# A change to a kernel

A Trainium2 kernel in Tile. Each change is traced through the code before it is run; then its result is given, and at the end why.

## The reference

~~~python
import jax, jax.numpy as jnp
from jax import lax
import numpy as np
D_MODEL = 1024
BATCH = 1
SEQ = 2048
DEPTH = 1
MIX_WIDTH = D_MODEL
CONV_WIDTH = MIX_WIDTH // 2
SGU_WIDTH = MIX_WIDTH - CONV_WIDTH
HEAD_DIM = 64
CONV_HEADS = CONV_WIDTH // HEAD_DIM
SGU_HEADS = SGU_WIDTH // HEAD_DIM
CONV_K = 3
CHUNK = 128
IN_COLS = 3 * CONV_WIDTH + 2 * SGU_WIDTH
D_FF = ((8 * D_MODEL // 3 + 255) // 256) * 256
N_MOD = 6
EPS = 1e-6
kernel_name = "hybrid_shortconv_chunked_sgu_adaln"
def rmsnorm(x, g):
    xf = x.astype(jnp.float32)
    xf = xf * lax.rsqrt(jnp.mean(xf * xf, axis=-1, keepdims=True) + EPS)
    return xf.astype(x.dtype) * g
def short_conv_mixer(bg, cg, h, conv_w):
    z = cg * h
    zp = jnp.pad(z, ((0, 0), (CONV_K - 1, 0), (0, 0)))
    s = z.shape[1]
    conv = sum(conv_w[k] * zp[:, k:k + s, :] for k in range(CONV_K))
    return bg * conv
def chunked_sgu_mixer(u, v, v_norm, w_s, b_s):
    bsz, s, _ = u.shape
    n_chunks = s // CHUNK
    v = rmsnorm(v, v_norm)
    vc = v.reshape(bsz, n_chunks, CHUNK, SGU_HEADS, HEAD_DIM)
    mask = jnp.tril(jnp.ones((CHUNK, CHUNK), dtype=w_s.dtype))
    ws = w_s * mask[None]
    mixed = jnp.einsum('hij,bcjhd->bcihd', ws, vc)
    mixed = mixed + jnp.transpose(b_s)[None, None, :, :, None]
    return u * mixed.reshape(bsz, s, SGU_WIDTH)
def setup_inputs(seed: int = 0) -> dict:
    key = jax.random.key(seed)
    ks = jax.random.split(key, 20)
    f32 = jnp.float32
    nrm = lambda k, shape, scale: jax.random.normal(k, shape, f32) * scale
    gain = lambda k, shape: 1.0 + 0.02 * jax.random.normal(k, shape, f32)
    return {
        "x": nrm(ks[0], (BATCH, SEQ, D_MODEL), 1.0),
        "c": nrm(ks[1], (BATCH, D_MODEL), 1.0),
        "w_mod": nrm(ks[2], (DEPTH, D_MODEL, N_MOD * D_MODEL), D_MODEL ** -0.5),
        "b_mod": nrm(ks[3], (DEPTH, N_MOD * D_MODEL), 0.01),
        "norm_mix": gain(ks[4], (DEPTH, D_MODEL)),
        "w_in": nrm(ks[5], (DEPTH, D_MODEL, IN_COLS), D_MODEL ** -0.5),
        "conv_w": nrm(ks[6], (DEPTH, CONV_K, CONV_WIDTH), CONV_K ** -0.5),
        "v_norm": gain(ks[7], (DEPTH, SGU_WIDTH)),
        "w_s": nrm(ks[8], (DEPTH, SGU_HEADS, CHUNK, CHUNK), CHUNK ** -0.5),
        "b_s": gain(ks[9], (DEPTH, SGU_HEADS, CHUNK)),
        "out_norm_a": gain(ks[10], (DEPTH, CONV_WIDTH)),
        "out_norm_b": gain(ks[11], (DEPTH, SGU_WIDTH)),
        "w_out": nrm(ks[12], (DEPTH, MIX_WIDTH, D_MODEL), MIX_WIDTH ** -0.5),
        "norm_ffn": gain(ks[13], (DEPTH, D_MODEL)),
        "w_up": nrm(ks[14], (DEPTH, D_MODEL, 2 * D_FF), D_MODEL ** -0.5),
        "w_down": nrm(ks[15], (DEPTH, D_FF, D_MODEL), D_FF ** -0.5),
        "norm_final": gain(ks[16], (D_MODEL,)),
    }
def reference(x, c, w_mod, b_mod, norm_mix, w_in, conv_w, v_norm, w_s, b_s,
              out_norm_a, out_norm_b, w_out, norm_ffn, w_up, w_down, norm_final):
    c_act = jax.nn.silu(c)
    for l in range(DEPTH):
        mod = c_act @ w_mod[l] + b_mod[l]
        sh_m, sc_m, g_m, sh_f, sc_f, g_f = [m[:, None, :] for m in jnp.split(mod, N_MOD, axis=-1)]
        h = rmsnorm(x, norm_mix[l]) * (1.0 + sc_m) + sh_m
        proj = h @ w_in[l]
        bg, cg, hc, u, v = jnp.split(
            proj, np.cumsum([CONV_WIDTH, CONV_WIDTH, CONV_WIDTH, SGU_WIDTH])[:4].tolist(), axis=-1)
        y_a = short_conv_mixer(bg, cg, hc, conv_w[l])
        y_b = chunked_sgu_mixer(jax.nn.gelu(u), jax.nn.gelu(v), v_norm[l], w_s[l], b_s[l])
        y_mix = jnp.concatenate([rmsnorm(y_a, out_norm_a[l]), rmsnorm(y_b, out_norm_b[l])], axis=-1)
        x = x + g_m * (y_mix @ w_out[l])
        h = rmsnorm(x, norm_ffn[l]) * (1.0 + sc_f) + sh_f
        gate, up = jnp.split(h @ w_up[l], 2, axis=-1)
        x = x + g_f * ((jax.nn.silu(gate) * up) @ w_down[l])
    return rmsnorm(x, norm_final)
_first_inputs = setup_inputs
def setup_inputs(seed=0):
    import zlib
    import numpy as np
    out = dict(_first_inputs(seed))
    spreads = {}
    factors = {'b_mod': 3.433,
     'norm_mix': 3.884,
     'v_norm': 8.0,
     'b_s': 8.0,
     'out_norm_a': 7.032,
     'out_norm_b': 7.067,
     'norm_ffn': 4.388,
     'norm_final': 2.906}
    for name, (base, spread) in spreads.items():
        noise = np.random.default_rng([zlib.crc32(name.encode()), seed]).standard_normal(out[name].shape)
        drawn = base * np.exp(spread * noise) if base else spread * noise
        out[name] = __import__('jax').numpy.asarray(drawn.astype(out[name].dtype))
    for name, factor in factors.items():
        out[name] = (out[name] * factor).astype(out[name].dtype)
    return out
_narrow_inputs = setup_inputs
def setup_inputs(seed=0):
    out = dict(_narrow_inputs(seed))
    wider = {'v_norm': 6.12, 'b_s': 4.27, 'out_norm_a': 3.33, 'out_norm_b': 3.36, 'norm_final': 3.24}
    for name, times in wider.items():
        mean = out[name].mean()
        out[name] = (mean + times * (out[name] - mean)).astype(out[name].dtype)
    return out
_drawn_inputs = setup_inputs
def setup_inputs(seed=0):
    import zlib
    import numpy as np
    out = dict(_drawn_inputs(seed))
    spreads = {}
    factors = {}
    for name, (base, spread) in spreads.items():
        noise = np.random.default_rng([zlib.crc32(name.encode()), seed]).standard_normal(out[name].shape)
        drawn = base * np.exp(spread * noise) if base else spread * noise
        out[name] = __import__('jax').numpy.asarray(drawn.astype(out[name].dtype))
    for name, factor in factors.items():
        out[name] = (out[name] * factor).astype(out[name].dtype)
    return out
~~~

## The kernel

This version passes the check below. Parts that the changes do not touch are left out, as marked.

~~~python
from contextlib import ExitStack, nullcontext
import concourse.bass as bass
import concourse.tile as tile
from concourse import mybir
from concourse.masks import make_identity
from concourse._compat import with_exitstack
F32 = mybir.dt.float32
F32R = mybir.dt.float32r
AF = mybir.ActivationFunctionType
ALU = mybir.AluOpType
P = 128
S = 2048
D = 1024
CW = 512
FF = 2816
HD = 64
NH = 8
Q = 512
NQ = S // Q
NB = 2
QB = NQ // NB
KT = D // P
CT = CW // P
NJ = FF // P
NPR = NJ // 2
EPS = 1e-6
HS = 0.375 ** 0.2
V_NMIX, V_NFFN, V_NFIN, V_ONA, V_ONB, V_CW, V_BMOD, V_BS = 0, 8, 16, 24, 28, 32, 44, 92
NVEC = 100
U_CONV, U_V, U_U, U_OUT, U_FF = 0, 12, 16, 20, 28
NU = U_FF + 3 * NJ
LEFT = {"P1": "A11", "P2": "A12", "P3": "S4", "P4": "A22", "P5": "S1", "P6": "S2", "P7": "S3"}
RIGHT = {"P1": "B11", "P2": "B21", "P3": "B22", "P4": "T4", "P5": "T1", "P6": "T2", "P7": "T3"}
RIGHTS = tuple(RIGHT.values())
# ... lines 35 to 47 left out
):
    nc = tc.nc
    const = ctx.enter_context(tc.tile_pool(name="const", bufs=1))
    pool = ctx.enter_context(tc.tile_pool(name="pool", bufs=1))
    psum = ctx.enter_context(tc.tile_pool(name="psum", bufs=8, space=bass.MemoryType.PSUM))
    gd = [{n: tc.dram_tile([P, NB, Q], F32, name=f"gd_{p}_{n}") for n in RIGHTS} for p in range(NPR)]
    sd = [tc.dram_tile([P, 4, 512], F32, name=f"sd_{p}") for p in range(NPR)]
    hd = [{n: tc.dram_tile([P, 4, Q], F32, name=f"hd_{b}_{n}") for n in RIGHTS} for b in range(NB)]
    xd = [[tc.dram_tile([P, 4, Q], F32, name=f"xd_{b}_{k}") for k in range(4)] for b in range(NB)]
    rd = [[tc.dram_tile([P, Q], F32, name=f"rd_{b}_{i}") for i in range(QB)] for b in range(NB)]
    def ps_tile(name):
        return psum.tile([P, Q], F32, tag="ps", name=name)
    def panel(name, shape, dt=F32R):
        return pool.tile(shape, dt, tag="panel", name=name, bufs=14)
    def xslot(name, shape, dt=F32):
        return pool.tile(shape, dt, tag="x", name=name, bufs=4)
    def wslot(name):
        return pool.tile([P, 2, 512], F32R, tag="w", name=name, bufs=6)
    def rawslot(name):
        return pool.tile([P, 1024], F32, tag="raw", name=name, bufs=4)
    def tmx(name):
        return pool.tile([P, Q + 2], F32, tag="t", name=name, bufs=17)
    def tmp(name):
        return tmx(name)[:, :Q]
    vec = const.tile([P, NVEC], F32, name="vec")
    ones_d = const.tile([P, P], F32, name="ones_d")
    nc.vector.memset(ones_d, 1.0 / D)
    ones_c = const.tile([P, P], F32, name="ones_c")
    nc.vector.memset(ones_c, 1.0 / CW)
    eps_t = const.tile([P, 1], F32, name="eps_t")
    nc.vector.memset(eps_t, EPS * HS ** -2)
    ident = const.tile([P, P], F32, name="ident")
    make_identity(nc, ident)
    mod = const.tile([P, 48], F32, name="mod")
    gain = const.tile([P, 2, KT], F32, name="gain")
    halo = const.tile([P, CT, 2], F32, name="halo")
    nc.vector.memset(halo, 0.0)
    vn_b = const.tile([P, CW], F32, name="vn_b")
    def vcol(i):
        return vec[:, i:i + 1]
    def gcol(dt):
        return mod[:, 40 + dt:41 + dt]
    def rsqrt_into(r, ms, n):
        nc.scalar.activation(r, ms, AF.Abs_reciprocal_sqrt, bias=eps_t, scale=HS ** -2)
        y = tmp("y")[:, :n]
        a = tmp("a")[:, :n]
        nc.vector.tensor_mul(y, r, r)
        nc.vector.scalar_tensor_tensor(out=y, in0=ms, scalar=EPS, in1=y, op0=ALU.add, op1=ALU.mult)
        nc.vector.scalar_tensor_tensor(
            out=a, in0=y, scalar=-10.0 / 3.0 * HS ** 2, in1=y, op0=ALU.add, op1=ALU.mult
        )
        nc.vector.scalar_tensor_tensor(out=r, in0=a, scalar=5.0 * HS ** 4, in1=r, op0=ALU.add, op1=ALU.mult)
    def square_into(acc, src, first, add=None):
        if first:
            square = nc.scalar.activation(acc, src, AF.Square)
        else:
            sq = tmp("sq")[:, :src.shape[-1]]
            square = nc.scalar.activation(sq, src, AF.Square)
            (add or nc.vector).tensor_add(acc, acc, sq)
        return square.ins
    def rms_finish(ms, n, name):
        r = tmp(f"R_{name}")[:, :n]
        rsqrt_into(r, ms, n)
        return r
    def rms_rows(sums, ones, name, ms=None):
        n = sums[0].shape[-1]
        ms = (ms or ps_tile(f"ms_{name}"))[:, :n]
        for k, s in enumerate(sums):
            nc.tensor.matmul(ms, ones, s, start=k == 0, stop=k == len(sums) - 1)
        return rms_finish(ms, n, name)
    def split(dst, src, sub=None):
        nc.scalar.copy(dst[:, 0, :], src)
        (sub or nc.vector).tensor_sub(dst[:, 1, :], src, dst[:, 0, :].bitcast(F32))
    last = {}
    def load_raw(u, name):
        raw = rawslot(f"raw_{name}")
        last["load"] = nc.sync.dma_start(raw, wts[u]).ins
        return raw
    def halves(u, name, slot=None):
        raw = load_raw(u, name)
        out = []
        for k in range(2):
            w = (slot or wslot)(f"w_{name}_{k}")
            split(w, raw[:, k * 512:k * 512 + 512])
            out.append(w)
        return out
    def mm3(ps, l_hi, l_lo, r_hi, r_lo, start, stop, onto=False):
        nc.tensor.matmul(ps, l_hi, r_hi, start=start, stop=False, skip_group_check=onto)
        nc.tensor.matmul(ps, l_hi, r_lo, start=False, stop=False, skip_group_check=onto)
        nc.tensor.matmul(ps, l_lo, r_hi, start=False, stop=stop, skip_group_check=onto)
    def project(ps, ws, hq, kts=range(KT)):
        for kt in kts:
            w = ws[kt // 4]
            ksl = slice(kt % 4 * P, kt % 4 * P + P)
            mm3(ps, w[:, 0, ksl], w[:, 1, ksl], hq[kt][:, 0, :], hq[kt][:, 1, :], kt == 0, kt == KT - 1)
    cw = xslot("cw", [P, 2, D])
    cb = cw[:, 0, :]
    def add_bias(t):
        nc.vector.tensor_add(mod[:, t:t + 1], mod[:, t:t + 1], vcol(V_BMOD + t))
    def modulation(t, w):
        nc.vector.scalar_tensor_tensor(
            out=w, in0=w, scalar=1.0, in1=cb, op0=ALU.mult, op1=ALU.mult, accum_out=mod[:, t:t + 1]
        )
        add_bias(t)
    def gains(i, g0, kt):
        nc.vector.scalar_tensor_tensor(
            out=gain[:, i, kt:kt + 1], in0=mod[:, 24 * i + 8 + kt:24 * i + 9 + kt], scalar=1.0,
            in1=vcol(g0 + kt), op0=ALU.add, op1=ALU.mult,
        )
    todo = list(range(16, 48))
    def more_modulation(n):
        for _ in range(min(n, len(todo))):
            t = todo.pop(0)
            raw = rawslot(f"wm_{t}")
            nc.sync.dma_start(raw, wmodT[t - 16])
            modulation(t, raw)
            if 32 <= t < 40:
                gains(1, V_NFFN, t - 32)
    def scaled(dst, src, r, i, kt):
        nc.vector.scalar_tensor_tensor(
            out=dst, in0=src, scalar=gain[:, i, kt:kt + 1], in1=r, op0=ALU.mult, op1=ALU.mult
        )
    def shifted(h, u, i, kt):
        sh = mod[:, 24 * i + kt:24 * i + kt + 1]
        nc.scalar.activation(h[:, 0, :], u, AF.Identity, bias=sh)
        nc.vector.scalar_tensor_tensor(
            out=h[:, 1, :], in0=u, scalar=sh, in1=h[:, 0, :].bitcast(F32), op0=ALU.add, op1=ALU.subtract
        )
    def load_x(q):
        xs = []
        for kt in range(KT):
            xt = tmx(f"xin_{q}_{kt}")[:, :Q]
            nc.sync.dma_start(xt, xT[q, :, kt, :])
            xs.append(xt)
        return xs
    def x_squares(q, xs, add=None):
        acc = tmp(f"acc_sx_{q}")
        for kt in range(KT):
            square_into(acc, xs[kt], kt == 0, add)
        return acc
    def hi_lo_views(name, n):
        out = []
        for k in range(n // 2):
            t = panel(f"{name}_{k}", [P, 2, 2, Q])
            out += [t[:, 0], t[:, 1]]
        return out
    class Inputs:
        def __init__(self, q):
            self.q, self.h, self.t = q, [], None
        def add(self, src, r, kt, busy=False):
# ... lines 198 to 210 left out
    class Conv:
        def __init__(self, b):
            self.b = b
            self.ya = None
            self.begun = set()
        def gate(self, ct, i, cg, hc, bg):
            b = self.b
            if self.ya is None:
# ... lines 219 to 237 left out
        def normalise(self, i):
            r = rms_rows([self.acc[i]], ones_c, f"a{self.b}_{i}")
            for ct in range(CT):
                nc.vector.tensor_mul(self.ya[i][:, ct, :], self.ya[i][:, ct, :], r)
        def split(self, i):
            views = hi_lo_views(f"ya_{self.b}_{i}", CT)
            for ct in range(CT):
                scaled_split(views[ct], self.ya[i][:, ct, :], vcol(V_ONA + ct))
            return views
    def scaled_split(h, src, col):
        nc.scalar.mul(h[:, 0, :], src, col)
        nc.vector.scalar_tensor_tensor(
            out=h[:, 1, :], in0=src, scalar=col, in1=h[:, 0, :].bitcast(F32), op0=ALU.mult, op1=ALU.subtract
        )
    def token_rms(t, name):
        n = Q // P
        ms = pool.tile([P, n], F32, tag="ms", name=f"ms_{name}", bufs=1)
        for c in range(n):
            sq = tmp(f"sq_{name}")
            nc.scalar.activation(sq, t[:, c, :], AF.Square, accum_out=ms[:, c:c + 1])
        nc.vector.tensor_scalar_mul(ms, ms, 1.0 / CW)
        r = pool.tile([P, n], F32, tag="rt", name=f"rt_{name}", bufs=2)
        rsqrt_into(r, ms, n)
        return r
    def token_major(u0, hqs, outs, name, after=lambda kt: None):
        pss = [[ps_tile(f"{name}_{i}_{c}") for c in range(Q // P)] for i in range(len(hqs))]
        for kt in range(KT):
# ... lines 265 to 293 left out
    def channel_major(y, name):
        out = hi_lo_views(f"yb_{name}", CT)
        for ct in range(CT):
            ps = ps_tile(f"tr_{name}_{ct}")
            for c in range(Q // P):
                csl = slice(c * P, c * P + P)
                nc.tensor.transpose(ps[:, csl], y[:, c, ct * P:ct * P + P], ident)
            scaled_split(out[ct], ps, vcol(V_ONB + ct))
        return out
    def spatial_weights(dst):
        nc.sync.dma_start(dst.rearrange("p (h i) -> p h i", h=NH), wsT)
        nc.gpsimd.affine_select(
            out=dst.rearrange("p (h i) -> p h i", h=NH), in_=dst.rearrange("p (h i) -> p h i", h=NH),
            compare_op=ALU.is_ge, fill=0.0, base=0, pattern=[[0, NH], [1, P]], channel_multiplier=-1,
        )
    def mixer(b, hT, conv, ws_sb, step):
        vn = [panel(f"v_{b}_{i}", [P, 4, Q], F32) for i in range(QB)]
        token_major(U_V, hT, vn, f"v{b}", lambda kt: (more_modulation(2), step()))
        for i in range(QB):
            conv.normalise(i)
        for i, v in enumerate(vn):
            r = token_rms(v, f"v{b}_{i}")
            for c in range(Q // P):
                nc.vector.scalar_tensor_tensor(
                    out=v[:, c, :], in0=v[:, c, :], scalar=r[:, c:c + 1], in1=vn_b, op0=ALU.mult, op1=ALU.mult
                )
        us = [panel(f"u_{b}_{i}", [P, 4, Q], F32) for i in range(QB)]
        y = []
        token_major(U_U, hT[:1], us[:1], f"u{b}_0", lambda kt: (more_modulation(1), step()))
        spatial_gate(us[0], vn[0], ws_sb, f"{b}_0")
        y.append(conv.split(0))
        def after(kt):
            step()
            if kt == 5:
                y[0] += channel_major(us[0], f"{b}_0")
        token_major(U_U, hT[1:], us[1:], f"u{b}_1", after)
        spatial_gate(us[1], vn[1], ws_sb, f"{b}_1")
        y.append(conv.split(1))
        return y, lambda: channel_major(us[1], f"{b}_1")
    def out_proj(b, y, late, step):
        xt = [xslot(f"x1_{b}_{k}", [P, 2, 2, Q]) for k in range(4)]
        for k in range(4):
            for d in range(2):
                nc.sync.dma_start(xt[k][:, d], xT[QB * b:QB * b + QB, :, 2 * k + d, :].rearrange("q p c -> p q c"))
        x1 = [xt[dt // 2][:, dt % 2] for dt in range(KT)]
        for i in range(QB):
            acc = tmp(f"s1_{b}_{i}")
            for dt in range(KT):
                ws = halves(U_OUT + dt, f"o{b}_{i}_{dt}")
                ps = ps_tile(f"o{b}_{i}_{dt}")
                project(ps, ws, y[i])
                x = x1[dt][:, i]
                nc.vector.scalar_tensor_tensor(
                    out=x, in0=ps, scalar=mod[:, 16 + dt:17 + dt], in1=x, op0=ALU.mult, op1=ALU.add
                )
                nc.sync.dma_start(xd[b][dt // 2][:, 2 * (dt % 2) + i, :], x)
                if dt < KT - 1:
                    square_into(acc, x, dt == 0)
                else:
                    sq = tmp("sq")
                    nc.scalar.activation(sq, x, AF.Square)
                if (i, dt) == (0, 1):
                    y[1] += late()
                step()
            late_rms.append((b, i, [acc, sq]))
    late_rms = []
    def finish_rms():
        for b, i, sums in late_rms:
            r = rms_rows(sums, ones_d, f"1{b}_{i}")
            nc.sync.dma_start(rd[b][i], r)
        late_rms.clear()
    def ffn_inputs(b):
        def put(name, kt, t):
            nc.sync.dma_start(hd[b][name][:, kt, :], t)
        def get(i, kt):
            t = tmp(f"b_{b}_{i}_{kt}")
            nc.sync.dma_start(t, xd[b][kt // 2][:, 2 * (kt % 2) + i, :])
            nc.gpsimd.tensor_mul(t, t, rs[i])
            nc.scalar.activation(
                t, t, AF.Identity, bias=mod[:, 24 + kt:25 + kt], scale=gain[:, 1, kt:kt + 1]
            )
            return t
        rs = [tmp(f"r_{b}_{i}") for i in range(QB)]
        for i in range(QB):
            nc.sync.dma_start(rs[i], rd[b][i])
        yield
        for kt in range(4):
            b11 = get(0, kt)
            put("B11", kt, b11)
            t1 = get(1, kt)
            yield
            nc.gpsimd.tensor_sub(t1, t1, b11)
            put("T1", kt, t1)
            t2 = get(1, kt + 4)
            put("B22", kt, t2)
            yield
            nc.gpsimd.tensor_sub(t2, t2, t1)
            put("T2", kt, t2)
            b21 = get(0, kt + 4)
            put("B21", kt, b21)
            yield
            nc.gpsimd.tensor_sub(b11, t2, b11)
            put("T3", kt, b11)
            nc.gpsimd.tensor_sub(b21, b21, t2)
            put("T4", kt, b21)
            yield
    def down_sums():
        def get(p, name):
            t = tmp(f"{name}_d{p}")
            u = U_FF + 3 * (2 * p + int(name[2]) - 1) + 2
            nc.sync.dma_start(t, wts[u][:, 512 * (int(name[1]) - 1):][:, :512])
            return t
        def put(p, name, t):
            nc.sync.dma_start(sd[p][:, ("S2", "S1", "S4", "S3").index(name), :], t)
        for p in range(NPR):
            a21, a22, a11 = [get(p, n) for n in ("A21", "A22", "A11")]
            yield
            nc.gpsimd.tensor_add(a21, a21, a22)
            put(p, "S1", a21)
            nc.gpsimd.tensor_sub(a11, a21, a11)
            put(p, "S2", a11)
            nc.gpsimd.tensor_sub(a22, a22, a11)
            put(p, "S3", a22)
            a12 = get(p, "A12")
            yield
            nc.gpsimd.tensor_sub(a12, a12, a11)
            put(p, "S4", a12)
            yield
    ORDER_UP = ("P1", "P2", "P5", "P6", "P7", "P4", "P3")
    ORDER_DOWN = ("P1", "P6", "P7", "P4", "P5", "P3", "P2")
    class Panel:
        def __init__(self, b):
            self.b, self.t = b, {}
        def load(self, name, k):
            t = panel(f"{name}_{self.b}_{k}", [P, 2, 2, Q])
            for i in range(2):
                raw = tmp(f"raw_{name}_{self.b}_{k}_{i}")
                nc.sync.dma_start(raw, hd[self.b][name][:, 2 * k + i, :])
                split(t[:, i], raw)
            self.t.setdefault(name, []).extend([t[:, 0], t[:, 1]])
        def steps(self):
            for p in ORDER_UP:
                for k in range(2):
                    self.load(RIGHT[p], k)
                    yield
        def product(self, p):
            for k in range(2):
                self.load(RIGHT[p], k)
    class Up:
        def __init__(self, b, j, t):
            self.b, self.j, self.t = b, j, t
            self.w, self.ps = {}, {}
            self.rg, self.ru = [load_raw(U_FF + 3 * j + k, f"gu{b}_{j}_{k}") for k in range(2)]
            self.sx = {}
        def put(self, name, src):
            if name[0] == "A":
                self.w[name] = wslot(f"{name}_{self.b}_{self.j}")
            else:
                k = "S1S2S3S4".index(name) // 4
                if k not in self.sx:
                    self.sx[k] = xslot(f"ws_{self.b}_{self.j}_{k}", [P, 2, 2, 512], F32R)
                self.w[name] = self.sx[k][:, int(name[1]) % 2]
            split(self.w[name], src)
        def weights(self, p):
            a11, a12, a21, a22 = self.rg[:, :512], self.rg[:, 512:], self.ru[:, :512], self.ru[:, 512:]
            if p == "P1":
                self.put("A11", a11)
                nc.gpsimd.tensor_add(a21, a21, a22)
                nc.gpsimd.tensor_sub(a11, a21, a11)
            elif p == "P2":
                self.put("A12", a12)
                nc.gpsimd.tensor_sub(a12, a12, a11)
            elif p == "P5":
                self.put("S1", a21)
            elif p == "P6":
                self.put("S2", a11)
            elif p == "P7":
                nc.gpsimd.tensor_sub(a21, a22, a11)
                self.put("S3", a21)
            elif p == "P4":
                self.put("A22", a22)
            else:
                self.put("S4", a12)
        def product(self, p):
            n = f"{self.b}_{self.j}"
            bank = {"P1": "a", "P2": "a", "P5": "d", "P3": "d", "P7": "c", "P4": "c", "P6": "b"}[p]
            first = p in ("P1", "P5", "P7", "P6")
            if first:
                self.ps[bank] = ps_tile(f"gu{n}_{bank}")
            ps = self.ps[bank]
            w, t = self.w[LEFT[p]], self.t[RIGHT[p]]
            for kt in range(4):
                ksl = slice(kt * P, kt * P + P)
                mm3(ps, w[:, 0, ksl], w[:, 1, ksl], t[kt][:, 0, :], t[kt][:, 1, :],
                    first and kt == 0, kt == 3, not first)
            getattr(self, "after_" + p, lambda: None)()
        def after_P1(self):
            self.u = tmx(f"u_{self.b}_{self.j}")[:, :Q]
            nc.scalar.copy(self.u, self.ps["a"])
        def after_P6(self):
            nc.vector.tensor_add(self.u, self.ps["b"], self.u)
        def after_P7(self):
            self.c22 = tmx(f"c22_{self.b}_{self.j}")[:, :Q]
            nc.vector.tensor_add(self.c22, self.ps["c"], self.u)
            nc.vector.tensor_add(self.c22, self.ps["d"], self.c22)
        def after_P2(self):
            self.s = tmp(f"s1_{self.b}_{self.j}")
            nc.scalar.activation(self.s, self.ps["a"], AF.Silu)
        def after_P4(self):
            self.g1 = tmp(f"g1_{self.b}_{self.j}")
            nc.vector.tensor_add(self.g1, self.ps["c"], self.u)
            nc.vector.tensor_mul(self.g1, self.g1, self.s)
        def after_P3(self):
            nc.vector.tensor_add(self.u, self.ps["d"], self.u)
            nc.scalar.activation(self.u, self.u, AF.Silu)
            nc.vector.tensor_mul(self.c22, self.c22, self.u)
    def up(b, t, step, after=lambda p: None):
        def sums(pair, us):
            def put(name, g):
                nc.sync.dma_start(gd[pair][name][:, b, :], g)
            (b11, t1), (b21, b22) = [(u.g1, u.c22) for u in us]
            nc.gpsimd.tensor_sub(t1, t1, b11)
            t2 = tmp(f"t2_{b}_{pair}")
            nc.gpsimd.tensor_sub(t2, b22, t1)
            put("B11", b11)
            put("B21", b21)
            put("B22", b22)
            put("T1", t1)
            put("T2", t2)
            nc.gpsimd.tensor_sub(b11, t2, b11)
            nc.gpsimd.tensor_sub(b21, b21, t2)
            put("T3", b11)
            put("T4", b21)
        for pair in range(NPR):
            us = [Up(b, 2 * pair + k, t) for k in range(2)]
            for p in ORDER_UP:
                for u in us:
                    u.weights(p)
            if pair:
                step()
            for p in ORDER_UP:
                for u in us:
                    u.product(p)
                if pair == NPR - 1:
                    after(p)
            if pair < NPR - 1:
                sums(pair, us)
        return lambda: sums(pair, us)
    def down(ready):
        x, ps = [[] for _ in range(NB)], {}
        fs = [Finish(b, x[b]) for b in range(NB)]
        def left(prod, p):
            w = wslot(f"{LEFT[prod]}_d{p}")
            name = LEFT[prod]
            if name[0] == "A":
                src = wts[U_FF + 3 * (2 * p + int(name[2]) - 1) + 2][:, 512 * (int(name[1]) - 1):][:, :512]
            else:
                src = sd[p][:, ("S2", "S1", "S4", "S3").index(name), :]
            raw = tmp(f"raw_{name}_d{p}")
            last["load"] = nc.sync.dma_start(raw, src).ins
            split(w, raw)
            return w
        def right(prod, p):
            t = panel(f"{RIGHT[prod]}_d{p}", [P, 2, NB * Q])
            raw = rawslot(f"raw_{RIGHT[prod]}_d{p}")
            nc.sync.dma_start(raw, gd[p][RIGHT[prod]].rearrange("p b q -> p (b q)"))
            split(t, raw)
            return [t[:, :, b * Q:b * Q + Q] for b in range(NB)]
        def products(prod, p, b, w, t, first):
            for s in range(4):
                ssl = slice(s * P, s * P + P)
                mm3(ps[b, s], w[:, 0, ssl], w[:, 1, ssl], t[:, 0, :], t[:, 1, :],
                    first and p == 0, p == NPR - 1, not first)
        def update(b, s, hi, i):
            dt = s + 4 * hi
            nc.vector.scalar_tensor_tensor(
                out=x[b][dt][:, i], in0=ps[b, s], scalar=gcol(dt), in1=x[b][dt][:, i], op0=ALU.mult, op1=ALU.add
            )
        lands = {"P1": (0, 0), "P6": (0, 1), "P7": (1, 1), "P4": (1, 0), "P5": (1, 1), "P3": (0, 1)}
        early = {("P1", p): (left("P1", p), right("P1", p)) for p in range(3)}
        ready()
        for prod in ORDER_DOWN[:-1]:
            first = prod in ("P1", "P5")
            if first:
                for b in range(NB):
                    for s in range(4):
                        ps[b, s] = ps_tile(f"d_{prod}_{b}_{s}")
            for p in range(NPR):
                w, t = early.pop((prod, p), None) or (left(prod, p), right(prod, p))
                for b in range(NB):
                    products(prod, p, b, w, t[b], first)
                if prod == "P1" and 2 <= p < 10:
                    b, k = (p - 2) % 2, (p - 2) // 2
                    xt = (panel if b else xslot)(f"x2_{b}_{k}", [P, 2, 2, Q], F32)
                    with tc.issue_after(last["load"]):
                        nc.sync.dma_start(xt.rearrange("p a q c -> p (a q) c"), xd[b][k])
                    x[b] += [xt[:, 0], xt[:, 1]]
                if p in (3, 7) and prod in ("P5", "P3"):
                    fs[p // 4].squares(int(prod == "P3"), range(4, KT))
            for b in range(NB):
                for s in range(4):
                    update(b, s, *lands[prod])
        lag = 3
        ready = {}
        for n in range(NPR + lag):
            while len(ready) < min(n + 4, NPR):
                ready[len(ready)] = left("P2", len(ready)), right("P2", len(ready))
            for b in range(NB):
                p = n - b * lag
                if p == 0:
                    for s in range(4):
                        ps[b, s] = ps_tile(f"d_P2_{b}_{s}")
                if 0 <= p < NPR:
                    w, t = ready[p]
                    products("P2", p, b, w, t[b], True)
            if n == 0:
                for f in fs:
                    f.squares(1, range(4))
                for f in fs:
                    f.normalise(1)
            for b in range(NB):
                if n == NPR - 1 + b * lag:
                    for s in range(4):
                        update(b, s, 0, 0)
                        fs[b].square(0, s)
            if n == NPR:
                fs[0].normalise(0)
        fs[1].normalise(0, (2, 5, 7))
    class Finish:
        def __init__(self, b, x):
            self.b, self.x, self.sums = b, x, {}
        def square(self, i, dt):
            sq = tmp("sq")
            nc.scalar.activation(sq, self.x[dt][:, i], AF.Square)
            self.sums.setdefault(i, []).append(sq)
        def squares(self, i, dts=range(KT)):
            acc = tmp(f"sf_{self.b}_{i}")
            for dt in dts:
                square_into(acc, self.x[dt][:, i], dt == dts[0], nc.gpsimd)
            self.sums.setdefault(i, []).append(acc)
        def normalise(self, i, shared=()):
            r = rms_rows(self.sums[i], ones_d, f"f{self.b}_{i}")
            for dt in range(KT):
                xi = self.x[dt][:, i]
                if dt in shared:
                    nc.scalar.mul(xi, xi, vcol(V_NFIN + dt))
                    nc.gpsimd.tensor_mul(xi, xi, r)
                else:
                    nc.vector.scalar_tensor_tensor(
                        out=xi, in0=xi, scalar=vcol(V_NFIN + dt), in1=r, op0=ALU.mult, op1=ALU.mult
                    )
                nc.sync.dma_start(outT[QB * self.b + i, :, dt, :], xi)
    def start():
        n = 8
        nc.scalar.activation(mod[:, 0:1], eps_t, AF.Silu)
        c_sb = rawslot("c_sb")[:1, :]
        nc.sync.dma_start(c_sb, crow)
        xs = load_x(0)
        nc.sync.dma_start(vec, vecs)
        cps = [ps_tile(f"c_{k}") for k in range(2)]
        for k in range(2):
# ... lines 655 to 657 left out
        pss = [ps_tile(f"c0_{u}_0") for u in range(n)]
        acc = tmp("sx_0")
        for kt in range(KT):
            square = square_into(acc, xs[kt], kt == 0)
            if kt in (3, 5):
                k = (kt - 3) // 2
                with tc.issue_after(square):
                    nc.scalar.activation(cb[:, k * Q:k * Q + Q], cps[k], AF.Silu, scale=float(D))
        nc.tensor.matmul(ms, ones_d, acc, start=True, stop=True)
        h0 = Inputs(0)
        for kt in range(KT):
# ... lines 669 to 686 left out
            if kt == 0:
                r = rms_finish(ms, Q, "x0")
                with tc.issue_after(nc.cur_bb.bb.instructions[-1]):
                    add_bias(0)
            h = h0.add(xs[kt], r, kt)
# ... lines 692 to 696 left out
        for k in range(2):
            half = panel(f"x_1_{k}", [P, 4, Q], F32)
            nc.sync.dma_start(half, xT[1, :, 4 * k:4 * k + 4, :])
            xs += [half[:, t, :] for t in range(4)]
        acc = x_squares(1, xs)
        row = {(u, 0): ps for u, ps in enumerate(pss)}
        def unit(u, i, h, ws=None):
            ws = ws or halves(U_CONV + u, f"c0_{u}_{i}")
            row[u, i] = ps_tile(f"c0_{u}_{i}")
            project(row[u, i], ws, h)
        def gate(ct, i):
            conv.gate(ct, i, *[row[3 * ct + k, i] for k in range(3)])
# ... lines 709 to 713 left out
        for kt in range(KT):
            h1.add(xs[kt], r, kt)
        gate(2, 0)
        spatial_weights(cw[:, 1, :])
        nc.sync.dma_start(vn_b, vnorm.partition_broadcast(P))
        for u in (9, 10, 11):
            unit(u, 0, h0.h)
# ... lines 721 to 727 left out
    def prepare(b, hT):
        for i in range(QB):
            q = QB * b + i
            with tc.issue_after(last["load"]):
                xs = load_x(q)
            yield
            h = Inputs(q)
            hT.append(h.h)
            acc = tmp(f"sx_{q}")
            for kt in range(KT):
                square_into(acc, xs[kt], kt == 0, nc.gpsimd)
                yield
            yield
            r = rms_rows([acc], ones_d, f"x{q}")
            for kt in range(KT):
                h.add(xs[kt], r, kt, True)
                yield
    def restart(b, hT, step):
        conv = Conv(b)
        ws_sb = xslot(f"ws_{b}", [P, D])
        spatial_weights(ws_sb)
        for ct in range(CT):
            ws = [halves(U_CONV + 3 * ct + k, f"c{b}_{ct}_{k}") for k in range(3)]
            for i in range(QB):
                row = []
                for k in range(3):
                    ps = ps_tile(f"c{b}_{3 * ct + k}_{i}")
                    project(ps, ws[k], hT[i])
                    row.append(ps)
                conv.gate(ct, i, *row)
                step()
            if ct == 0:
                finish_rms()
        return hT, conv, ws_sb
    def stepper(g, n=1):
        return lambda: [next(g, None) for _ in range(n)]
    hT, conv, ws_sb = start()
    y, late = mixer(0, hT, conv, ws_sb, lambda: None)
    hT = []
    g = prepare(1, hT)
    out_proj(0, y, late, stepper(g, 3))
    for _ in g:
        pass
    g = ffn_inputs(0)
    step = stepper(g)
    restart_step = lambda: None if late_rms else step()
    hT, conv, ws_sb = restart(1, hT, restart_step)
    y, late = mixer(1, hT, conv, ws_sb, step)
    for _ in g:
        pass
    panels = [Panel(b) for b in range(NB)]
    g = panels[0].steps()
    out_proj(1, y, late, stepper(g))
    for _ in g:
        pass
    g = ffn_inputs(1)
    def step():
        finish_rms()
        next(g, None)
        next(g, None)
    ready = up(0, panels[0].t, step, panels[1].product)
    ready()
    g = down_sums()
    next(g)
    next(g)
    down(up(1, panels[1].t, stepper(g, 4)))
def _columns(a):
    return a.reshape(-1, P).T
def _k_tiles(w):
    return w.reshape(-1, P, w.shape[1]).transpose(1, 0, 2)
def _layouts(x, c, w_mod, b_mod, norm_mix, w_in, conv_w, v_norm, w_s, b_s,
             out_norm_a, out_norm_b, w_out, norm_ffn, w_up, w_down, norm_final):
    import numpy as np
    units = []
    for ct in range(CT):
        for k in (1, 2, 0):
            o = k * CW + ct * P
            units.append(_k_tiles(w_in[0][:, o:o + P]))
    for o in (2048, 1536):
        for k in range(4):
            units.append(_k_tiles(w_in[0][2 * k * P:(2 * k + 2) * P, o:o + CW]))
    for dt in range(KT):
        units.append(_k_tiles(w_out[0][:, dt * P:dt * P + P]))
    for j in range(NJ):
        units.append(_k_tiles(w_up[0][:, j * P:j * P + P]))
        units.append(_k_tiles(w_up[0][:, FF + j * P:FF + j * P + P]))
        units.append(w_down[0][j * P:j * P + P])
    pairs = w_mod[0].T.reshape(6, KT, P, D)[:2].transpose(1, 2, 0, 3)
    vecs = np.concatenate(
# ... lines 817 to 828 left out
def kernel(**inputs):
    import numpy as np
    import concourse.bacc as bacc
    from concourse.bass_utils import run_bass_kernel_spmd
    nc = bacc.Bacc("TRN2", target_bir_lowering=False, num_devices=1, dynamic_dma_scratch_size=1024)
    arrays, args = {}, []
    for name, a in _layouts(**{k: np.asarray(v) for k, v in inputs.items()}).items():
        a = np.ascontiguousarray(a)
        arrays[f"in_{name}"] = a
        args.append(nc.dram_tensor(f"in_{name}", a.shape, mybir.dt.from_np(a.dtype), kind="ExternalInput").ap())
    out = nc.dram_tensor("outT", (NQ, P, KT, Q), F32, kind="ExternalOutput").ap()
    with tile.TileContext(nc) as tc:
        trunk_kernel(tc, *args, out)
    r = run_bass_kernel_spmd(nc, [arrays], core_ids=[0])
# ... lines 843 to 845 left out
~~~

## The check

Each version is built for the chip and then run in the instruction-level simulator with its race detector on. The run must end, and the outputs must be finite and agree with the reference within bounds. A version can fail by a data race, a semaphore race, a deadlock, NaN or inf, wrong values, a read of memory that it has not written, or a refusal by the build. The simulator fills memory that was never written with NaN and refuses most reads of bytes that still belong to an earlier tile. Tile gives a tile its slot at its first write; tiles of one tag take their slots in the order in which the code first writes them, while other ready work may be reordered; a deadlock over slots is found when the kernel is built.

## Change 1, to the kernel above

~~~diff
--- before.py
+++ after.py
@@ -362,9 +362,20 @@
             r = rms_rows(sums, ones_d, f"1{b}_{i}")
             nc.sync.dma_start(rd[b][i], r)
         late_rms.clear()
+    class Late:
+        def __init__(self):
+            self.stores = []
+        def put(self, dst, t):
+            self.stores.append((dst, t))
+        def flush(self):
+            with tc.issue_after(last["load"]):
+                for dst, t in self.stores:
+                    nc.sync.dma_start(dst, t)
+            self.stores = []
     def ffn_inputs(b):
+        late = Late()
         def put(name, kt, t):
-            nc.sync.dma_start(hd[b][name][:, kt, :], t)
+            late.put(hd[b][name][:, kt, :], t)
         def get(i, kt):
             t = tmp(f"b_{b}_{i}_{kt}")
             nc.sync.dma_start(t, xd[b][kt // 2][:, 2 * (kt % 2) + i, :])
@@ -382,63 +393,70 @@
             put("B11", kt, b11)
             t1 = get(1, kt)
             yield
+            late.flush()
             nc.gpsimd.tensor_sub(t1, t1, b11)
             put("T1", kt, t1)
             t2 = get(1, kt + 4)
             put("B22", kt, t2)
             yield
+            late.flush()
             nc.gpsimd.tensor_sub(t2, t2, t1)
             put("T2", kt, t2)
             b21 = get(0, kt + 4)
             put("B21", kt, b21)
             yield
+            late.flush()
             nc.gpsimd.tensor_sub(b11, t2, b11)
             put("T3", kt, b11)
             nc.gpsimd.tensor_sub(b21, b21, t2)
             put("T4", kt, b21)
             yield
+            late.flush()
     def down_sums():
+        late = Late()
         def get(p, name):
             t = tmp(f"{name}_d{p}")
             u = U_FF + 3 * (2 * p + int(name[2]) - 1) + 2
             nc.sync.dma_start(t, wts[u][:, 512 * (int(name[1]) - 1):][:, :512])
             return t
         def put(p, name, t):
-            nc.sync.dma_start(sd[p][:, ("S2", "S1", "S4", "S3").index(name), :], t)
+            late.put(sd[p][:, ("S2", "S1", "S4", "S3").index(name), :], t)
         for p in range(NPR):
             a21, a22, a11 = [get(p, n) for n in ("A21", "A22", "A11")]
-            yield
             nc.gpsimd.tensor_add(a21, a21, a22)
             put(p, "S1", a21)
             nc.gpsimd.tensor_sub(a11, a21, a11)
             put(p, "S2", a11)
+            yield
+            late.flush()
             nc.gpsimd.tensor_sub(a22, a22, a11)
             put(p, "S3", a22)
             a12 = get(p, "A12")
-            yield
             nc.gpsimd.tensor_sub(a12, a12, a11)
             put(p, "S4", a12)
             yield
-    ORDER_UP = ("P1", "P2", "P5", "P6", "P7", "P4", "P3")
+            late.flush()
+    ORDER_UP = ("P1", "P5", "P6", "P2", "P7", "P3", "P4")
     ORDER_DOWN = ("P1", "P6", "P7", "P4", "P5", "P3", "P2")
     class Panel:
         def __init__(self, b):
             self.b, self.t = b, {}
-        def load(self, name, k):
-            t = panel(f"{name}_{self.b}_{k}", [P, 2, 2, Q])
-            for i in range(2):
-                raw = tmp(f"raw_{name}_{self.b}_{k}_{i}")
-                nc.sync.dma_start(raw, hd[self.b][name][:, 2 * k + i, :])
-                split(t[:, i], raw)
-            self.t.setdefault(name, []).extend([t[:, 0], t[:, 1]])
+        def load(self, name):
+            self.raw = []
+            for kt in range(4):
+                raw = tmp(f"raw_{name}_{self.b}_{kt}")
+                nc.sync.dma_start(raw, hd[self.b][name][:, kt, :])
+                self.raw.append(raw)
+        def split(self, name):
+            self.t[name] = hi_lo_views(f"{name}_{self.b}", 4)
+            for kt in range(4):
+                split(self.t[name][kt], self.raw[kt])
         def steps(self):
             for p in ORDER_UP:
-                for k in range(2):
-                    self.load(RIGHT[p], k)
-                    yield
-        def product(self, p):
-            for k in range(2):
-                self.load(RIGHT[p], k)
+                self.load(RIGHT[p])
+                yield
+                self.split(RIGHT[p])
+                yield
     class Up:
         def __init__(self, b, j, t):
             self.b, self.j, self.t = b, j, t
@@ -460,24 +478,24 @@
                 self.put("A11", a11)
                 nc.gpsimd.tensor_add(a21, a21, a22)
                 nc.gpsimd.tensor_sub(a11, a21, a11)
+            elif p == "P5":
+                self.put("S1", a21)
+                nc.gpsimd.tensor_sub(a21, a22, a11)
+            elif p == "P6":
+                self.put("S2", a11)
             elif p == "P2":
                 self.put("A12", a12)
                 nc.gpsimd.tensor_sub(a12, a12, a11)
-            elif p == "P5":
-                self.put("S1", a21)
-            elif p == "P6":
-                self.put("S2", a11)
             elif p == "P7":
-                nc.gpsimd.tensor_sub(a21, a22, a11)
                 self.put("S3", a21)
-            elif p == "P4":
+            elif p == "P3":
+                self.put("S4", a12)
+            else:
                 self.put("A22", a22)
-            else:
-                self.put("S4", a12)
         def product(self, p):
             n = f"{self.b}_{self.j}"
-            bank = {"P1": "a", "P2": "a", "P5": "d", "P3": "d", "P7": "c", "P4": "c", "P6": "b"}[p]
-            first = p in ("P1", "P5", "P7", "P6")
+            bank = {"P5": "d", "P3": "d", "P2": "e"}.get(p, "a")
+            first = p in ("P1", "P5", "P2")
             if first:
                 self.ps[bank] = ps_tile(f"gu{n}_{bank}")
             ps = self.ps[bank]
@@ -486,60 +504,93 @@
                 ksl = slice(kt * P, kt * P + P)
                 mm3(ps, w[:, 0, ksl], w[:, 1, ksl], t[kt][:, 0, :], t[kt][:, 1, :],
                     first and kt == 0, kt == 3, not first)
-            getattr(self, "after_" + p, lambda: None)()
+            return getattr(self, "after_" + p)()
+        def copy(self, name, bank):
+            t = tmp(f"{name}_{self.b}_{self.j}")
+            return t, nc.scalar.copy(t, self.ps[bank]).ins
         def after_P1(self):
-            self.u = tmx(f"u_{self.b}_{self.j}")[:, :Q]
-            nc.scalar.copy(self.u, self.ps["a"])
+            self.s, ins = self.copy("s", "a")
+            return ins
+        def after_P5(self):
+            self.c22, ins = self.copy("c22", "d")
+            return ins
         def after_P6(self):
-            nc.vector.tensor_add(self.u, self.ps["b"], self.u)
+            self.u, ins = self.copy("u", "a")
+            return ins
+        def after_P2(self):
+            nc.vector.tensor_add(self.s, self.ps["e"], self.s)
+            return nc.scalar.activation(self.s, self.s, AF.Silu).ins
         def after_P7(self):
-            self.c22 = tmx(f"c22_{self.b}_{self.j}")[:, :Q]
-            nc.vector.tensor_add(self.c22, self.ps["c"], self.u)
-            nc.vector.tensor_add(self.c22, self.ps["d"], self.c22)
-        def after_P2(self):
-            self.s = tmp(f"s1_{self.b}_{self.j}")
-            nc.scalar.activation(self.s, self.ps["a"], AF.Silu)
-        def after_P4(self):
-            self.g1 = tmp(f"g1_{self.b}_{self.j}")
-            nc.vector.tensor_add(self.g1, self.ps["c"], self.u)
-            nc.vector.tensor_mul(self.g1, self.g1, self.s)
+            return nc.vector.tensor_add(self.c22, self.ps["a"], self.c22).ins
         def after_P3(self):
             nc.vector.tensor_add(self.u, self.ps["d"], self.u)
             nc.scalar.activation(self.u, self.u, AF.Silu)
-            nc.vector.tensor_mul(self.c22, self.c22, self.u)
-    def up(b, t, step, after=lambda p: None):
-        def sums(pair, us):
-            def put(name, g):
-                nc.sync.dma_start(gd[pair][name][:, b, :], g)
-            (b11, t1), (b21, b22) = [(u.g1, u.c22) for u in us]
+            return nc.vector.tensor_mul(self.c22, self.c22, self.u).ins
+        def after_P4(self):
+            return nc.vector.tensor_mul(self.s, self.ps["a"], self.s).ins
+    class Pair:
+        def __init__(self, b, p, t):
+            self.b, self.p = b, p
+            self.us = [Up(b, 2 * p + k, t) for k in range(2)]
+        def weights(self, prod):
+            for u in self.us:
+                u.weights(prod)
+        def product(self, prod):
+            for u in self.us:
+                ins = u.product(prod)
+            return ins
+        def put(self, name, g):
+            nc.sync.dma_start(gd[self.p][name][:, self.b, :], g)
+        def sums(self):
+            (b11, t1), (b21, b22) = [(u.s, u.c22) for u in self.us]
             nc.gpsimd.tensor_sub(t1, t1, b11)
-            t2 = tmp(f"t2_{b}_{pair}")
-            nc.gpsimd.tensor_sub(t2, b22, t1)
-            put("B11", b11)
-            put("B21", b21)
-            put("B22", b22)
-            put("T1", t1)
-            put("T2", t2)
-            nc.gpsimd.tensor_sub(b11, t2, b11)
-            nc.gpsimd.tensor_sub(b21, b21, t2)
-            put("T3", b11)
-            put("T4", b21)
-        for pair in range(NPR):
-            us = [Up(b, 2 * pair + k, t) for k in range(2)]
-            for p in ORDER_UP:
-                for u in us:
-                    u.weights(p)
-            if pair:
-                step()
-            for p in ORDER_UP:
-                for u in us:
-                    u.product(p)
-                if pair == NPR - 1:
-                    after(p)
-            if pair < NPR - 1:
-                sums(pair, us)
-        return lambda: sums(pair, us)
-    def down(ready):
+            self.t2 = tmp(f"t2_{self.b}_{self.p}")
+            nc.gpsimd.tensor_sub(self.t2, b22, t1)
+        def stores(self):
+            (b11, t1), (b21, b22) = [(u.s, u.c22) for u in self.us]
+            for name, g in (("B11", b11), ("B21", b21), ("B22", b22), ("T1", t1), ("T2", self.t2)):
+                self.put(name, g)
+            nc.gpsimd.tensor_sub(b11, self.t2, b11)
+            nc.gpsimd.tensor_sub(b21, b21, self.t2)
+        def last_stores(self):
+            self.put("T3", self.us[0].s)
+            self.put("T4", self.us[1].s)
+    def ups(panels, begin, backgrounds):
+        todo = [(b, p) for b in range(NB) for p in range(NPR)]
+        pair, before = begin, None
+        for n, (b, p) in enumerate(todo):
+            after = Pair(*todo[n + 1], panels[todo[n + 1][0]].t) if n + 1 < len(todo) else None
+            bg = backgrounds[b]
+            due = pair.due
+            for k, prod in enumerate(ORDER_UP):
+                ins = pair.product(prod)
+                with tc.issue_after(ins):
+                    if k == 0 and due:
+                        pair.weights(due)
+                    if k and after:
+                        after.weights(ORDER_UP[k - 1])
+                if p == NPR - 1 and b + 1 < NB:
+                    if k:
+                        panels[b + 1].split(RIGHT[ORDER_UP[k - 1]])
+                    panels[b + 1].load(RIGHT[prod])
+                elif p == 0 and b and k == 0:
+                    panels[b].split(RIGHT[ORDER_UP[-1]])
+                if before:
+                    if k == 0:
+                        before.sums()
+                    if k == 3:
+                        with tc.issue_after(last["load"]):
+                            before.stores()
+                    if k == 5:
+                        with tc.issue_after(last["load"]):
+                            before.last_stores()
+                if k in (2, 5):
+                    next(bg, None)
+            if after:
+                after.due = ORDER_UP[-1]
+            before, pair = pair, after
+        return before
+    def down(last_pair):
         x, ps = [[] for _ in range(NB)], {}
         fs = [Finish(b, x[b]) for b in range(NB)]
         def left(prod, p):
@@ -571,7 +622,9 @@
             )
         lands = {"P1": (0, 0), "P6": (0, 1), "P7": (1, 1), "P4": (1, 0), "P5": (1, 1), "P3": (0, 1)}
         early = {("P1", p): (left("P1", p), right("P1", p)) for p in range(3)}
-        ready()
+        last_pair.sums()
+        last_pair.stores()
+        last_pair.last_stores()
         for prod in ORDER_DOWN[:-1]:
             first = prod in ("P1", "P5")
             if first:
@@ -776,21 +829,20 @@
     for _ in g:
         pass
     panels = [Panel(b) for b in range(NB)]
-    g = panels[0].steps()
+    def begin():
+        yield from panels[0].steps()
+    g = begin()
     out_proj(1, y, late, stepper(g))
     for _ in g:
         pass
-    g = ffn_inputs(1)
-    def step():
+    first = Pair(0, 0, panels[0].t)
+    for prod in ORDER_UP:
+        first.weights(prod)
+    first.due = None
+    def inputs():
         finish_rms()
-        next(g, None)
-        next(g, None)
-    ready = up(0, panels[0].t, step, panels[1].product)
-    ready()
-    g = down_sums()
-    next(g)
-    next(g)
-    down(up(1, panels[1].t, stepper(g, 4)))
+        yield from ffn_inputs(1)
+    down(ups(panels, first, [inputs(), down_sums()]))
 def _columns(a):
     return a.reshape(-1, P).T
 def _k_tiles(w):
~~~

### Trace

1. Hunks in order.
- `Late`: a list of pending stores, emitted by `flush` under `tc.issue_after(last["load"])`.
- `ffn_inputs`: `put` only queues; a flush follows each yield. DRAM `hd`, tag `t`.
- `down_sums`: the same for `sd[p]`, now two yields per p instead of three, with no first yield before the sums.
- `ORDER_UP` becomes P1, P5, P6, P2, P7, P3, P4.
- `Panel`: `load` fills four `t` tiles, `split` turns them into two `panel` tiles.
- `Up`: banks a, d, e; new evacuations.
- `Pair` and `ups` replace `up`: next pair's weights are made during the current pair; tags `raw`, `w`, `x`, `t`, `ps`.
- `down` takes `last_pair` and runs its sums and stores.
- The tail of the kernel builds `first`, `inputs()` and `down_sums()` as backgrounds.

2. Are the new sums the same product? Bank a takes P1, then P6, P7 and P4; d takes P5 then P3; e takes P2. `s` copies P1 and `after_P2` makes silu(P1+P2). `u` copies P1+P6. `c22` copies P5 and gains P1+P6+P7. P3 lands on d, so `u` becomes P1+P6+P5+P3. Finally a holds P1+P6+P7+P4 and multiplies `s`. These are the four earlier blocks. Only P1, P5 and P2 use `start`. The Trainium skill's PSUM page allows a synchronised read of a partial sum inside a group, and each bank here is its own tile, so no second `start` clears another group. The arithmetic closes.

3. Are the left operands right when made in the new order? P1 stores A11, then a21 becomes S1 and a11 becomes S2. P5 stores S1, then a21 = A22 - S2 = S3. P6 stores S2. P2 stores A12, then a12 = A12 - S2 = S4. P7, P3 and P4 store S3, S4 and A22. Each overwrite follows its split in code, so Tile orders it.

4. Do the weight slots close a cycle? Tag `w` has 6: A11, A12, A22 for two units. The next A11 is written at k=1, after P1 used the old one; the next A12 at k=4, after P2 at k=3; the next A22 at the following k=0, after P4 at k=6. Tag `x` has 4: S1/S2 share a tile, S3/S4 share another. The next S1 is at k=2 after product P6; the next S3 at k=5 after product P3. Tag `raw` has 4: the next loads precede, in code, the A22 split at k=0, but that split needs only P1's evacuation and a free `w` slot, neither of which needs the new raws. No cycle appears.

5. PSUM: a pair uses 6 of 8 banks, a0 a1 d0 d1 e0 e1. The next a0 and a1 take the remaining two, and d0' waits for an old bank whose last read belongs to the previous pair. That closes.

6. Tag `t`, 17 slots. At k=2 the current pair holds s, c22, u for two units, 6; the previous pair holds four and `t2`, 5; total 11. The `ffn_inputs` background at k=2 holds two `rs` and three others: 16. At pair 10 of b=0 the background has ended and `panels[1].load` adds 4: 15. With `down_sums` at k=2, the two tiles being flushed and three new ones give 16. The flush waits on the last raw load, which waits on the A22 split at k=0, not on a later `t` tile. No deadlock is found.

7. Is `hd[1]` complete before `panels[1].load` in pair 10? `ffn_inputs` yields once and then 4 times for each of 4 kt, 17 yields; the flush of the last T3 and T4 comes on call 18. `if k in (2, 5): next(bg, None)` gives two calls per pair, so call 18 is made in pair 8. Complete before pair 10 in code order. The `ffn_inputs(0)` generator is drained by `for _ in g: pass`. Closed.

8. The same count for `down_sums`. Per p: gets, S1 and S2 queued, `yield`, flush, S3 and S4 queued, `yield`, `late.flush()`. First trips: call 1 queues S1 and S2 of p=0; call 2 flushes them and queues S3 and S4; call 3 flushes S3 and S4 of p=0 and starts p=1. In the middle, p=5 starts on call 11, queues S3/S4 on call 12 and is flushed on call 13. For the last, p=10 starts on call 21, queues S3/S4 on call 22, and needs call 23 for the flush.

9. How many calls are made? `bg = backgrounds[b]`, and b=1 has NPR = 11 pairs. Each runs seven products with calls at k=2 and k=5: 22. No call is made for b=0, since that uses `inputs()`. Removed with the old text were the two `next(g)` and `stepper(g, 4)`, which gave 2 + 40 = 42 calls against 33 yields. The new `ups` ends with `return before`, and the tail is `down(ups(panels, first, [inputs(), down_sums()]))`. Nothing drains the generator, so call 23 never happens. The queue of p=10, holding S3 and S4, is dropped.

10. Who else writes those bytes? `sd[10][:, 3, :]` (S3) and `sd[10][:, 2, :]` (S4) are written only through `put` in `down_sums`. `last_stores` writes `gd`, not `sd`. In `down`, `left("P7", 10)` has LEFT S3 and loads `src = sd[p][:, ("S2", "S1", "S4", "S3").index(name), :]`, index 3; `left("P3", 10)` loads index 2. Both loops run `for p in range(NPR)`, so p=10 is reached on every schedule. The load takes bytes of a DRAM tile that nothing wrote.

11. Remaining places. S1 and S2 of p=10 are flushed on call 22, so P5 and P6 read written bytes. `Panel.split` calls the outer `split`, because a method body does not see class names. `after.due` is set before that pair becomes `pair`, and `first.due = None`. `panels[1]` splits T4 at k=0 of b=1 before P4 reads it. Panel slots: B11 of panel 1 is split after P1 of pair 10 last used panel 0's B11, so 14 suffice.

12. Weighing: algebra, weight slots, PSUM and `t` slots close. The missing 23rd step is certain on every schedule: the first effect is the P7 load of `sd[10]` index 3, never written, with S4 following in P3. The forecast is a failure by a read of unwritten memory; the resulting NaN is its consequence and the nearest alternative label.

Verdict before the run: it reads memory that it has not written, or goes out of bounds (chance of passing: 4 in 100).

### Result

The version produced NaN or inf.

~~~text
NonfiniteError: sd_10_153 has 65536 nan elements, 100%
~~~

## Trying a fix

Steps 8 to 10 of the trace found this fault. The message's 65536 elements are 128 × 512, one slot of `sd_10`, all NaN: the S3 load of `left("P7", 10)`. A repair can supply call 23; draining at the end of `ups` also covers S4.

~~~diff
--- before.py
+++ after.py
@@ -590,4 +590,7 @@
                 after.due = ORDER_UP[-1]
             before, pair = pair, after
+        for bg in backgrounds:
+            for _ in bg:
+                pass
         return before
     def down(last_pair):
~~~

The drain makes call 23, so S3 and S4 of p=10 are stored before `down` writes its loads. `inputs()` already ended on call 18, so draining it emits nothing. The two stores wait on sums already in the code, are issued after an earlier raw load, and take no new slot. Their `t` tiles stay live slightly longer, well within 17. What remains is a fault hidden in the products after P7, where `down` is unchanged. Chance of passing: 92 in 100.

The patched version passed the check.

The run confirms that call 23 was missing; the version was not run on a chip. The patch cures the fault and gives up nothing of the change: the queued stores are emitted after the last pair. The tail could drain `down_sums()` between `ups` and `down` instead. The message names no load; that it is the S3 load follows from `ORDER_DOWN`, which puts P7 before P3, and from the `t` tiles of these loads, which are first written in code order.

## Why change 1 failed

The rule comes from the code: stores queued by `Late.put` reach the program only when `flush` runs, and `down_sums` flushes S3 and S4 only on the resumption after the second `yield` of each p. Before the change `put` issued each store at once, so none waited for a later resumption.

A chip would be harmed too: by the code the DRAM bytes are unwritten there, so whatever they held would enter the products (not run).

The trace in hindsight. Steps 8 to 10 decided it, and their recount agrees with the code. The result confirms the unwritten read; it surfaced as NaN, which step 12 named as its consequence. The slot tally of step 6 and the orders of steps 3 to 5 rest on printed lines; that the patched version passes shows the build finds no slot deadlock there. No second fault showed. Step 1 is wrong in a detail that changes nothing: the first `yield` of `ffn_inputs`, before its loop, has no flush after it, and nothing is queued there.

To carry over. When a generator's stores are deferred to its next resumption, count resumptions against yields plus one and check who drains it, because the last queued stores vanish silently if the caller stops at the yield count or sooner.
